# A change to a kernel

A Trainium2 kernel in Tile. Each change is traced through the code before it is run; then its result is given, and at the end why.

## The inputs

From the reference program:

~~~python
D_MODEL = 2048
BATCH = 1
SEQ = 256
DEPTH = 1
CTX_LEN = 256
GRID_W = 64
MIX_W = 2 * D_MODEL
SSD_W = MIX_W // 2
SSD_HEADS = 32
SSD_HEAD_DIM = SSD_W // SSD_HEADS
SSD_GROUPS = 8
SSD_STATE = 128
SSD_CHUNK = 128
CONV_W = 5
MLP_W = MIX_W - SSD_W
MLP_GROUPS = 16
MLP_GROUP_DIM = MLP_W // MLP_GROUPS
MLP_CHUNK = 128
GN = SSD_GROUPS * SSD_STATE
XBC_W = SSD_W + 2 * GN
DT_W = 2 * SSD_HEADS
IN_W = XBC_W + DT_W + SSD_W + 3 * MLP_W
EPS = 1e-6
kernel_name = "hybrid_ssd_chunkmlp_prefix_dit"
_drawn_inputs = setup_inputs
def setup_inputs(seed: int = 0) -> dict:
    key = jax.random.key(seed)
    ks = jax.random.split(key, 20)
    D = D_MODEL
    nrm = jax.random.normal
    x = nrm(ks[0], (BATCH, SEQ, D), jnp.float32)
    c = nrm(ks[1], (BATCH, D), jnp.float32)
    ctx = nrm(ks[2], (BATCH, CTX_LEN, D), jnp.float32)
    c_ctx = nrm(ks[3], (D,), jnp.float32)
    w_ada = nrm(ks[4], (DEPTH, D, 3 * D), jnp.float32) * (0.5 * D ** -0.5)
    b_ada = 0.01 * nrm(ks[5], (DEPTH, 3 * D), jnp.float32)
    g_pre = 1.0 + 0.05 * nrm(ks[6], (DEPTH, D), jnp.float32)
    g_post = 1.0 + 0.05 * nrm(ks[7], (DEPTH, D), jnp.float32)
    w_in = nrm(ks[8], (DEPTH, D, IN_W), jnp.float32) * D ** -0.5
    conv_w = nrm(ks[9], (DEPTH, CONV_W, XBC_W), jnp.float32) * CONV_W ** -0.5
    conv_b = 0.01 * nrm(ks[10], (DEPTH, XBC_W), jnp.float32)
    u_dt = jax.random.uniform(ks[11], (DEPTH, 2, SSD_HEADS), jnp.float32)
    dt0 = jnp.exp(u_dt * (np.log(0.1) - np.log(0.001)) + np.log(0.001))
    dt_bias = dt0 + jnp.log(-jnp.expm1(-dt0))
    a_log = jnp.log(jax.random.uniform(ks[12], (DEPTH, 2, SSD_HEADS), jnp.float32, 1.0, 16.0))
    d_skip = 1.0 + 0.1 * nrm(ks[13], (DEPTH, SSD_HEADS), jnp.float32)
    g_ssd = 1.0 + 0.05 * nrm(ks[14], (DEPTH, SSD_W), jnp.float32)
    g_v = 1.0 + 0.05 * nrm(ks[15], (DEPTH, MLP_W), jnp.float32)
    w_s = nrm(ks[16], (DEPTH, MLP_GROUPS, MLP_CHUNK, MLP_CHUNK), jnp.float32) * (0.5 * MLP_CHUNK ** -0.5)
    b_s = 1.0 + 0.05 * nrm(ks[17], (DEPTH, MLP_GROUPS, MLP_CHUNK), jnp.float32)
    g_mlp = 1.0 + 0.05 * nrm(ks[18], (DEPTH, MLP_W), jnp.float32)
    w_out = nrm(ks[19], (DEPTH, MIX_W, D), jnp.float32) * MIX_W ** -0.5
    return {"x": x, "c": c, "ctx": ctx, "c_ctx": c_ctx, "w_ada": w_ada, "b_ada": b_ada,
            "g_pre": g_pre, "g_post": g_post, "w_in": w_in, "conv_w": conv_w, "conv_b": conv_b,
            "dt_bias": dt_bias, "a_log": a_log, "d_skip": d_skip, "g_ssd": g_ssd, "g_v": g_v,
            "w_s": w_s, "b_s": b_s, "g_mlp": g_mlp, "w_out": w_out}
def setup_inputs(seed=0):
    import zlib
    import numpy as np
    out = dict(_drawn_inputs(seed))
    spreads = {}
    factors = {'ctx': 5.583,
     'c_ctx': 5.269,
     'b_ada': 4.933,
     'g_post': 3.74,
     'conv_b': 8.0,
     'd_skip': 5.914,
     'g_ssd': 5.385,
     'g_v': 8.0,
     'b_s': 6.198,
     'g_mlp': 5.461}
    for name, (base, spread) in spreads.items():
        noise = np.random.default_rng([zlib.crc32(name.encode()), seed]).standard_normal(out[name].shape)
        drawn = base * np.exp(spread * noise) if base else spread * noise
        out[name] = __import__('jax').numpy.asarray(drawn.astype(out[name].dtype))
    for name, factor in factors.items():
        out[name] = (out[name] * factor).astype(out[name].dtype)
    return out
~~~

## The kernel

This version passes the check below. Parts that the changes do not touch are left out, as marked.

~~~python
from contextlib import ExitStack
import concourse.bass as bass
import concourse.tile as tile
from concourse import mybir
from concourse.masks import make_identity
from concourse._compat import with_exitstack
F32 = mybir.dt.float32
F32R = mybir.dt.float32r
BF16 = mybir.dt.bfloat16
AF = mybir.ActivationFunctionType
ALU = mybir.AluOpType
PSUM = bass.MemoryType.PSUM
P = 128
D = 2048
KT = D // P
TOK = 512
EPS = 1e-6
NGRP = 8
FIRST = (0, 1, 2, 3, 12, 13, 15)
REST = tuple(i for i in range(32) if i not in FIRST)
NST = len(FIRST)
WST = 64 + NST * P
WH = 64 + 3 * P
NSING = 4
KD = 12
XROW = ((6, 7, 8, 9), (10, 11, 12, 13, 14), (), (), (), (), (), (15,))
LAST = (-1, 4, 5, 0, 1, 2, 3, 6)
WSSD = (0, 1, 2, 3, 4, 12, 5, 6, 13, 7, 8, 14, 9, 10, 15, 11)
C_BADA, C_GPRE, C_GSSD, C_GMLP, C_BS, C_CW, C_CB, C_GPOST, NPC = 0, 48, 64, 80, 96, 112, 272, 304, 320
def _tile_order():
    order = []
    for g in range(NGRP):
        order += [2 * g, 2 * g + 1, 16 + g, 24 + g]
    return order
@with_exitstack
def tile_hybrid_ssd_mlp(
    ctx: ExitStack,
    tc: tile.TileContext,
    xch: bass.AP,
    xtok: bass.AP,
    ccols: bass.AP,
    crow: bass.AP,
    wada: bass.AP,
    pcols: bass.AP,
    dtp: bass.AP,
    dskip: bass.AP,
    gv: bass.AP,
    wst: bass.AP,
    wxbc: bass.AP,
    wlat: bass.AP,
    wsp: bass.AP,
    wout: bass.AP,
    out: bass.AP,
):
    nc = tc.nc
    ORDER = _tile_order()
    def mkpool(**kw):
        return tc.tile_pool(reuse_waits="tile", **kw)
    cpool = ctx.enter_context(mkpool(name="cpool", bufs=1))
    hpool = ctx.enter_context(mkpool(name="hpool", bufs=1))
    wp = {}
    def load_raw(src, name):
        raw = wp["raw"].tile([P, 2048], F32, tag="raw", name=name)
        nc.sync.dma_start(raw, src)
        return raw
    def split(raw, n, name):
        hi = wp["spl"].tile([P, n], F32R, tag="hi", name=f"hi_{name}")
        lo = wp["spl"].tile([P, n], F32R, tag="lo", name=f"lo_{name}")
        nc.scalar.copy(hi, raw)
        nc.vector.tensor_tensor(lo, raw, hi.bitcast(F32), op=ALU.subtract)
        return hi, lo
    ypad = ctx.enter_context(mkpool(name="ypad", bufs=1, side="right"))
    ypad.tile([P, 120], F32, name="ypad")
    ypool = ctx.enter_context(mkpool(name="ypool", bufs=1, side="right"))
    y = ypool.tile([P, 4, 2, 512], F32, tag="big16", name="y")
    st = ExitStack()
    stx = st.enter_context(mkpool(name="stx", bufs=1, side="right"))
    wp["spl"] = st.enter_context(mkpool(name="spl0", bufs=3, side="right"))
    st2 = st.enter_context(mkpool(name="st2", bufs=2, side="right"))
    st3 = st.enter_context(mkpool(name="st3", bufs=3, side="right"))
    stp = st.enter_context(mkpool(name="stp", bufs=1, side="right"))
    wp["raw"] = st.enter_context(mkpool(name="raw0", bufs=6, side="right"))
    pc = cpool.tile([P, NPC], F32, name="pc")
    nc.scalar.dma_start(pc[:, 0:C_GSSD], pcols[:, 0:C_GSSD])
    ident = cpool.tile([P, P], F32, name="ident")
    make_identity(nc, ident)
    ones = cpool.tile([P, P], F32, name="ones")
    nc.vector.memset(ones, 1.0)
    def tri(pool, name, sgn, strict):
        t = pool.tile([P, P], F32, name=name)
        nc.gpsimd.memset(t, 1.0)
        nc.gpsimd.affine_select(
            out=t, in_=t, pattern=[[sgn, P]], compare_op=ALU.is_gt if strict else ALU.is_ge,
            fill=0.0, base=0, channel_multiplier=-sgn,
        )
        return t
    tri_le = tri(cpool, "tri_le", 1, False)
    tri_ge = tri(cpool, "tri_ge", -1, False)
    tri_lt = tri(cpool, "tri_lt", 1, True)
    tri_gt = tri(cpool, "tri_gt", -1, True)
    dsk = cpool.tile([P, 32], F32, name="dsk")
    hab = stp.tile([P, KT, 2, 2], F32, name="hab")
    bab = stp.tile([P, KT, 2], F32, name="bab")
    nc.vector.tensor_scalar(bab[:, :, 0], pc[:, C_BADA + 16 : C_BADA + 32], 1.0, None, op0=ALU.add)
    nc.vector.tensor_copy(bab[:, :, 1], pc[:, C_BADA : C_BADA + 16])
    gate = cpool.tile([P, 32], F32, name="gate")
    nc.gpsimd.memset(gate, 0.0)
    cpool.tile([P, 64], F32, name="cpad")
    hhi = [hpool.tile([P, TOK], F32R, name=f"hhi{k}") for k in range(KT)]
    hlo = [hpool.tile([P, TOK], F32R, name=f"hlo{k}") for k in range(KT)]
    def mm3(ps, whi, wlo, k, start, stop, lat_only=False):
        s = slice(256, 512) if lat_only else slice(0, 512)
        nc.tensor.matmul(ps, lhsT=whi, rhs=hhi[k][:, s], start=start, stop=False)
        nc.tensor.matmul(ps, lhsT=whi, rhs=hlo[k][:, s], start=False, stop=False)
        nc.tensor.matmul(ps, lhsT=wlo, rhs=hhi[k][:, s], start=False, stop=stop)
    def bc(ap, axis, n):
        u = ap.unsqueeze(axis)
        shp = list(u.shape)
        shp[axis] = n
        return u.to_broadcast(shp)
    def yseg(j):
        return y[:, j % 4, j // 4]
# ... lines 123 to 125 left out
    slot = (1, 2, 0, 3)
# ... lines 127 to 129 left out
    at = yseg(0)[:, 256:512].rearrange("p (t h) -> p t h", t=4)
    fold = yseg(7)[:, 256:320]
    nc.vector.tensor_reduce(fold, ident.rearrange("p (g m) -> p m g", g=2), axis=mybir.AxisListType.X, op=ALU.add)
    acp = ctx.enter_context(mkpool(name="acp", bufs=2, space=PSUM))
    sps = ctx.enter_context(mkpool(name="sps", bufs=6, space=PSUM))
    def spt(shape, name):
        return sps.tile(shape, F32, tag="s", name=name)
    xT = stx.tile([P, KT, TOK], F32, name="xT")
    epsc = stp.tile([P, 1], F32, name="epsc")
    nc.vector.memset(epsc, EPS)
    sc = stp.tile([P, KT, 32], F32, name="sc")
    nc.vector.memset(sc, 0.0)
    sc2 = stp.tile([P, KT, 2], F32, name="sc2")
    nc.sync.dma_start(sc2, ccols)
    sqr = st3.tile([P, WST], F32, tag="wst", name="sqr")[:, 0:512], stp.tile([P, 512], F32, name="sqf")
    cb, cbj = (yseg(2), yseg(3)), yseg(0)
    part = {}
    sel = stp.tile([P, 4, 32], F32, name="sel")
# ... lines 148 to 150 left out
    UNITS = [(kt,) for kt in range(NSING)] + [(m, m + 1) for m in range(NSING, KT, 2)]
    def ada_place(ci):
        if ci < 2 * NSING:
            return ci // 2, 64, 8 * (ci % 2), 8
        return (ci - 2 * NSING) // 4 + NSING, 128, 4 * (ci % 4 - 1), 4
    def ada_load(*cs):
        for ci in cs:
            if ci >= 2 * NSING and ci % 4 == 3:
                ada_load2(ci)
            else:
                ada_raw[ci] = load_raw(wada[ci], f"ada_{ci}")
    ada_ps = {}
    def ada_rows(c):
        u, k0 = c // 2, 8 * (c % 2)
        if k0 == 0:
            ada_ps[u] = spt([P, 512], f"psada{u}")
        ps = ada_ps[u]
        raw = ada_raw.pop(c)
        for kk in range(8):
            g = kk % 4
            nc.tensor.matmul(ps[32 * g : 32 * g + 32, 0:256], lhsT=sc[:, k0 + kk, :], rhs=raw[:, kk * 256 : (kk + 1) * 256],
                             start=k0 == 0 and kk < 4, stop=k0 > 0 and kk >= 4)
    def ada_keep(u):
        cp = st2.tile([P, 256], F32, tag="cp", name=f"adac{u}")
        nc.vector.tensor_copy(cp, ada_ps[u][:, 0:256])
        ada_ps[u] = cp, ada_ps[u][:, 256:260]
    def ada_sum(u):
        cp, pt = ada_ps[u]
        for q in range(2):
            nc.tensor.matmul(pt[:, 2 * q : 2 * q + 2], lhsT=cp[:, q * P : (q + 1) * P], rhs=sel[:, 0, 0:2],
                             start=True, stop=True)
    def ada_one(u):
        pt = ada_ps.pop(u)[1]
        for q in range(2):
            nc.scalar.activation(hab[:, u, q, :], pt[:, 2 * q : 2 * q + 2], AF.Identity, bias=bab[:, u, q : q + 1])
    def ada_mm(ci):
        u, n, k0, nk = ada_place(ci)
        if k0 == 0:
            ada_ps[u] = spt([P, 512], f"psada{u}")
        ps = ada_ps[u]
        raw = ada_raw.pop(ci)
        for kk in range(nk):
            k = k0 + kk
            for g in range(4):
                o = (kk * 4 + g) * n
                nc.tensor.matmul(ps[32 * g : 32 * g + 32, 0:n], lhsT=sc[:, k, :], rhs=raw[:, o : o + n],
                                 start=k == 0, stop=k == (KT if u < NSING else KD) - 1)
    def ada_part(u, i):
        q, v = divmod(i, 2)
        if i == 0:
            part[u] = ada_raw.pop(4 * u - 2 * NSING), st2.tile([P, 4, 2], F32, tag="part", name=f"part{u}")
        raw, acc = part[u]
        nc.vector.scalar_tensor_tensor(cbj, raw[:, q * 512 : (q + 1) * 512], 1.0, cb[v], op0=ALU.mult, op1=ALU.mult,
                                       accum_out=acc[:, q, v : v + 1])
    def ada_bias(u):
        acc = part[u][1]
        m = UNITS[u][0]
        if u == len(UNITS) - 1:
            nc.vector.memset(pc[:, C_GSSD : C_GSSD + 1], 0.0)
            nc.vector.memset(dsk[:, 0:1], 0.0)
        nc.vector.tensor_tensor(acc, acc, bc(bab[:, m : m + 2].rearrange("p k q -> p (k q)"), 2, 2), op=ALU.add)
    def ada_fin(u):
        ps = ada_ps.pop(u)
        n = 64 * len(UNITS[u])
        tr = st2.tile([P, 128], F32, tag="row", name=f"adat{u}")
        nc.vector.transpose(tr[:, 0:n], ps[:, 0:n])
        m = UNITS[u][0]
        b = part.pop(u)[1] if u in part else bc(bab[:, m], 2, 2)
        nc.vector.tensor_tensor(hab[:, m : m + n // 64].rearrange("p k q v -> p (k q) v"),
                                tr[:, 0:n].rearrange("p (q r) -> p q r", r=32)[:, :, 0:2], b, op=ALU.add)
    ET = mybir.EngineType
# ... lines 222 to 224 left out
    def wst_load(kt):
        w = st3.tile([P, WST], F32, tag="wst", name=f"wst{kt}")
        nc.sync.dma_start(w, wst[kt])
        wraw[kt] = w
# ... lines 229 to 231 left out
    def ada_load2(c):
        ada_raw[c] = raw = wp["raw"].tile([P, 2048], F32, tag="raw", name=f"ada_{c}")
        for hf in range(2):
            nc.sync.dma_start(raw[:, hf * 1024 : (hf + 1) * 1024], wada[c][:, hf * 1024 : (hf + 1) * 1024])
    ada_load2(1)
    wraw[0] = st3.tile([P, WST], F32, tag="wst", name="wst0")
# ... lines 238 to 246 left out
    def warm(*ns):
        for n in ns:
            nc.tensor.matmul(psw[:, 0:n], lhsT=ones, rhs=ones[:, 0:1].to_broadcast([P, n]), start=True, stop=True)
    warm(512, 512, 512)
    pcv = [acp.tile([P, 512], F32, tag="acc", name=f"pscb{v}") for v in range(2)]
# ... lines 252 to 276 left out
    rc = stp.tile([P, KT], F32, name="rc")
# ... lines 278 to 286 left out
    for i in range(6):
        psx.append(spt([P, 512], f"psx{i}") if i < 4 else acp.tile([P, 512], F32, tag="acc", name=f"psx{i}"))
# ... lines 289 to 291 left out
    def split_hi(kt, a=0, b=WST):
        if a == 0:
            sp0[kt] = (wp["spl"].tile([P, WST + 64], F32R, tag="hi", name=f"hi_st{kt}"),
                       wp["spl"].tile([P, WST - 64], F32R, tag="lo", name=f"lo_st{kt}"))
        nc.scalar.copy(sp0[kt][0][:, 64 + a : 64 + b], wraw[kt][:, a:b])
    def split_dt(kt):
        hi = sp0[kt][0]
        nc.vector.tensor_tensor(hi[:, 0:64], wraw[kt][:, 0:64], hi[:, 64:P].bitcast(F32), op=ALU.subtract)
    def split_lo(kt, a=64, b=WST):
        hi, lo = sp0[kt]
        nc.vector.tensor_tensor(lo[:, a - 64 : b - 64], wraw[kt][:, a:b], hi[:, 64 + a : 64 + b].bitcast(F32), op=ALU.subtract)
    def scale_x(kt):
        nc.vector.scalar_tensor_tensor(xT[:, kt, :], xT[:, kt, :], pc[:, C_GPRE + kt : C_GPRE + kt + 1], rb,
                                       op0=ALU.mult, op1=ALU.mult)
    def make_h(kt, i):
        t = (hhi[kt], xT[:, kt, :])[i]
        for v, s in enumerate((slice(256, 512), slice(0, 256))):
            nc.scalar.activation(t[:, s], xT[:, kt, s], AF.Identity, bias=hab[:, kt, 1, v : v + 1],
                                 scale=hab[:, kt, 0, v : v + 1])
    def make_hs(kt, i):
        a, b = hab[:, kt, 0], hab[:, kt, 1]
        t = (hhi[kt], xT[:, kt, :])[i]
        nc.scalar.activation(t[:, 256:512], xT[:, kt, 256:512], AF.Identity, bias=b[:, 0:1], scale=a[:, 0:1])
        nc.vector.tensor_scalar(t[:, 0:256], xT[:, kt, 0:256], a[:, 1:2], b[:, 1:2], op0=ALU.mult, op1=ALU.add)
    def make_hl(kt):
        nc.vector.tensor_tensor(hlo[kt], xT[:, kt, :], hhi[kt].bitcast(F32), op=ALU.subtract)
    def dt_tok():
        nc.scalar.copy(zdt, psdt)
        ps = spt([P, 4, 64], "pstok")
        for t in range(4):
            nc.tensor.matmul(ps[:, slot[t], :], lhsT=zdt[:, t * P : (t + 1) * P], rhs=fold, start=True, stop=True)
        nc.vector.tensor_tensor(zt.rearrange("p (t h) -> p t h", t=4), ps, bc(dtc, 1, 4), op=ALU.add)
    def row_steps(kt):
        m = [("m", i) for i in range(-1, NST)]
# ... lines 326 to 356 left out
    STEPS = {"a": ada_mm, "f": ada_fin, "v": lambda ui: ada_part(*ui), "b": ada_bias, "r": ada_rows, "x": scale_x, "e": make_hl, "s": lambda ni: make_hs(*ni), "k": ada_keep, "g": ada_sum, "o": ada_one,
             "h": lambda ni: make_h(*ni), "c": split_hi, "c1": lambda n: split_hi(n, 0, WH), "c2": lambda n: split_hi(n, WH), "d": split_dt, "l": split_lo,
             "l1": lambda n: split_lo(n, 64, WH), "l2": lambda n: split_lo(n, WH)}
    def dt_mm(kt, low):
        nc.tensor.matmul(psdt, lhsT=sp0[kt][0][:, 0:P], rhs=(hhi, hlo)[low][kt], start=kt == 0 and not low,
                         stop=kt == KT - 1 and bool(low))
    def step(kt, what, i):
        if what in STEPS:
            STEPS[what](i)
        elif what == "z":
            nc.vector.tensor_copy(zq[i], psx[4 + i])
        elif what == "t":
            dt_tok()
        elif i < 0:
            dt_mm(kt, 0)
            if kt == KT - 1:
                dt_mm(kt, 1)
        elif what == "w":
            dt_mm(kt, 1)
        elif what in "pq":
            whi, wlo = sp0[kt]
            wh = whi[:, (i + 1) * P : (i + 2) * P]
            if what == "p":
                nc.tensor.matmul(psx[i], lhsT=wh, rhs=hhi[kt], start=kt == 0, stop=False)
                nc.tensor.matmul(psx[i], lhsT=wlo[:, i * P : (i + 1) * P], rhs=hhi[kt], start=False, stop=False)
            else:
                nc.tensor.matmul(psx[i], lhsT=wh, rhs=hlo[kt], start=False, stop=False)
        else:
            whi, wlo = sp0[kt]
            mm3(psx[i], whi[:, (i + 1) * P : (i + 2) * P], wlo[:, i * P : (i + 1) * P], kt,
                kt == 0 and i < 6, kt == KT - 1 and i != 3, ORDER[FIRST[i]] >= 24)
    split_hi(0, 0, WH)
    scale_x(0)
# ... lines 390 to 399 left out
    for kt in range(KT):
        cs = (2 * kt + 6, 2 * kt + 7) if kt + 3 < KT else ()
        q = 0 if kt < NSING - 2 or kt % 2 else 2
        ada_load(*cs[:q])
        if kt < KT - 2:
            wst_load(kt + 2)
        ada_load(*cs[q:])
        for what, i in row_steps(kt):
            step(kt, what, i)
        if kt == KT - 3:
            nc.sync.dma_start(dtc, dtp[0:1].partition_broadcast(P))
# ... lines 411 to 419 left out
    cv1 = cvs.enter_context(mkpool(name="cv1", bufs=1))
    cv2 = cvs.enter_context(mkpool(name="cv2", bufs=2))
    cv3 = cvs.enter_context(mkpool(name="cv3", bufs=3))
    stream = [wxbc[i] for i in range(len(REST))] + [wlat[i] for i in range(64)]
    stream += [wout[16 + j] for j in range(16)] + [wout[j] for j in WSSD]
    hold = {2 * (len(stream) - 16 + n) + hf: 4 * (j - 12) + 2 * hf
# ... lines 426 to 428 left out
    def load_to(n):
        while pos[0] < min(n, len(stream)):
            raws[pos[0]] = load_raw(stream[pos[0]], f"w{pos[0]}")
            pos[0] += 1
    def raw_half(u):
        load_to(u // 2 + 3)
        return raws[u // 2][:, (u % 2) * 1024 : (u % 2 + 1) * 1024]
    def split_hi(u):
        raw = raw_half(u)
        hi = wp["spl"].tile([P, 1024], F32R, tag="hi", name=f"hi_w{u}")
        nc.scalar.copy(hi, raw)
        halves[u] = (hi, None)
    def split_lo(u):
        hi = halves[u][0]
        lo = wp["spl"].tile([P, 1024], F32R, tag="lo", name=f"lo_w{u}")
        nc.vector.tensor_tensor(lo, raw_half(u), hi.bitcast(F32), op=ALU.subtract)
        halves[u] = (hi, lo)
    def split_to(n):
        while pos[1] < min(n, 2 * len(stream)):
            u = pos[1]
            raw = raw_half(u)
            if u in hold:
                for q in range(2):
                    rq, t = raw[:, q * 512 : (q + 1) * 512], hold[u] + q
                    nc.scalar.copy(hhi[t], rq)
                    nc.vector.tensor_tensor(hlo[t], rq, hhi[t].bitcast(F32), op=ALU.subtract)
            else:
                halves[u] = split(raw, 1024, f"w{u}")
            pos[1] += 1
    def half(u):
        if pos[1]:
            split_to(u + 4)
        else:
            later(0.1, lambda: split_hi(u + 3))
            later(1.4, lambda: split_lo(u + 3))
        return halves.pop(u)
# ... lines 465 to 467 left out
    def later(dt, fn):
        queue.append((now[0] + dt, seq[0], fn))
        seq[0] += 1
    def pump(dt=0.0, flush=False):
        now[0] += dt
        while True:
            due = [q for q in queue if flush or q[0] <= now[0]]
            if not due:
                return
            q = min(due)
            queue.remove(q)
            q[2]()
    done = {}
    def conv_tile(i, src, d0, ds):
# ... lines 482 to 486 left out
        T = {}
        def tap0():
            if ch < 16:
                o = cv3.tile([P, n], F32, tag="xs", name=f"xbc{i}")
            else:
                o = cv2.tile([P, n], F32, tag="cs" if lat else "bs", name=f"xbc{i}")
            nc.scalar.activation(o, src, AF.Identity, bias=pc[:, C_CB + i : C_CB + i + 1], scale=cw[:, 2:3])
            T["o"] = o
        def taps():
# ... lines 496 to 498 left out
            for k in (0, 1, 3, 4):
                s = k - 2
                parts = [(o4, src4, 64)]
                if not lat:
                    parts.append((o[:, 0:256], src[:, 0:256], 256))
                for (a, z, w) in parts:
                    o0, o1 = max(0, -s), w - max(0, s)
                    ao = a[..., o0:o1]
                    zi = z[..., o0 + s : o1 + s]
                    nc.vector.scalar_tensor_tensor(ao, zi, cw[:, k : k + 1], ao, op0=ALU.mult, op1=ALU.add)
        def silu():
            nc.scalar.activation(T["o"], T["o"], AF.Silu)
            done[i] = T["o"]
        later(d0, tap0)
        later(d0 + 0.9, taps)
        later(d0 + ds, silu)
    dtt = cv1.tile([P, 4, 64], F32, name="dtt")
    ed = cv1.tile([P, 384], F32, name="ed")
    acol = yseg(7)[:, 384:512].rearrange("p (a h) -> p a h", a=4)
    arow = yseg(6)[0:32].rearrange("p (a q) -> p a q", a=4)
    acs = drp.tile([32, 4 * P], F32, name="acs")
    eu = ed.rearrange("p (u h) -> p u h", h=32)
    def wctx(t, d):
        return eu[:, 4 + t if d == 0 else t]
    def wlt(d):
        return eu[:, 3 - d]
    eac = ed[:, 192:320].rearrange("p (c d h) -> p c d h", c=2, d=2)
    eat = ed[:, 320:384].rearrange("p (d h) -> p d h", d=2)
    def dt_all():
        nc.scalar.activation(A, A, AF.Exp)
        nc.vector.scalar_tensor_tensor(e, zt, -1.0, zt, op0=ALU.mult, op1=ALU.min)
        split_hi(0)
        nc.scalar.activation(e, e, AF.Exp)
        split_lo(0)
        split_hi(1)
        nc.vector.tensor_scalar(s1, e, 2.0, None, op0=ALU.add)
        nc.vector.reciprocal(s1, s1)
        split_hi(2)
        nc.vector.tensor_tensor(s1, s1, e, op=ALU.mult)
        nc.vector.tensor_tensor(s2, s1, s1, op=ALU.mult)
        nc.vector.tensor_scalar(pl, s2, 2.0 / 15.0, None, op0=ALU.mult)
        split_lo(1)
        for m in (13, 11, 9, 7, 5, 3):
            nc.vector.scalar_tensor_tensor(pl, pl, 2.0 / m, s2, op0=ALU.add, op1=ALU.mult)
        nc.vector.scalar_tensor_tensor(pl, pl, 2.0, s1, op0=ALU.add, op1=ALU.mult)
        nc.vector.scalar_tensor_tensor(dtt.rearrange("p t h -> p (t h)"), zt, 0.0, pl, op0=ALU.max, op1=ALU.add)
        nc.vector.scalar_tensor_tensor(at, dtt, -1.0, bc(A, 1, 4), op0=ALU.mult, op1=ALU.mult)
        split_lo(2)
    def dt_decay():
        psd = spt([P, 384], "psd")
        pu = psd.rearrange("p (u h) -> p u h", h=32)
        a8 = at.rearrange("p t (d h) -> p (t d) h", d=2)
        terms = [
            (tri_lt, slice(0, 3), slice(3, 8, 2)),
            (tri_gt, slice(3, 6), slice(0, 5, 2)),
            (ones, slice(1, 5, 3), slice(3, 5)),
            (tri_le, slice(6, 9, 2), slice(0, 7, 6)),
            (tri_ge, slice(7, 10, 2), slice(1, 8, 6)),
            (ones, slice(10, 12), slice(0, 8, 7)),
        ]
        for n, (m, dst, src) in enumerate(terms):
            nc.tensor.matmul(pu[:, dst, :], lhsT=m, rhs=a8[:, src, :], start=n == 0, stop=n == len(terms) - 1)
        nc.scalar.activation(ed, psd, AF.Exp)
    def dt_weights():
        d8 = dtt.rearrange("p t (d h) -> p (t d) h", d=2)
        nc.vector.tensor_tensor(eu[:, 0:3], eu[:, 0:3], d8[:, 3:8:2], op=ALU.mult)
        nc.vector.tensor_tensor(eu[:, 3:6], eu[:, 3:6], d8[:, 0:5:2], op=ALU.mult)
    def dt_rows():
        psa = spt([32, 4, P], "psa")
        for d in range(2):
            for c in range(2):
                nc.tensor.matmul(psa[:, d * 2 + c, :], lhsT=at[:, 3 * c, d * 32 : (d + 1) * 32],
                                 rhs=tri_le if d == 0 else tri_ge, start=True, stop=True)
        nc.scalar.copy(arow, psa)
    def dt_out():
        nc.gpsimd.dma_start(acs, arow.rearrange("h a q -> h (a q)"))
        row_load(0)
    def dt_cols():
        pst = spt([P, 4, 32], "pst")
        for a in range(4):
            nc.tensor.transpose(pst[:, a, :], arow[:, a, :], ident[0:32, 0:32])
        nc.scalar.mul(acol, pst, -1.0)
    rows_ = {}
    def row_load(g):
        if g >= NGRP:
            return
        R = cv1.tile([P, 4, 2, 2, P], F32, tag="R", name=f"R{g}")
        nc.gpsimd.dma_start(R.rearrange("p h d c q -> p (h d c q)"),
                            acs[4 * g : 4 * g + 4, :].rearrange("h x -> (h x)").unsqueeze(0).partition_broadcast(P))
        rows_[g] = R
    gs_ = {}
    def hp(ap):
        return ap.rearrange("p (h q) -> p h q", h=4)
    def by_pe(g, what):
        return g == 0 or g == NGRP - 1 and what != "x0"
    def turn(T, src, nm):
        nc.vector.transpose(T.rearrange("p (b g c) -> p g b c", b=4, g=4), src.rearrange("p (g b c) -> p g b c", g=4, b=4))
        D = drt.tile([64, 1024], F32, tag="D", name=f"D{nm}")
        nc.sync.dma_start(D.rearrange("(b g a) (i c) -> (a i) (b g) c", b=4, g=4, c=32),
                            T.rearrange("p (u c) -> p u c", c=32))
        return D
    def turned(dst, D):
        for b in range(4):
            nc.sync.dma_start(dst[32 * b : 32 * b + 32].rearrange("p (u c) -> p u c", c=32),
                                D[16 * b : 16 * b + 16, :].rearrange("u (i c) -> i u c", c=32))
    def ssd_x(g, xi):
        S = gs_.setdefault(g, {})
        if xi == 0:
            S["xk"] = cv2.tile([P, 2, 4, P], F32, tag="xk", name=f"xk{g}")
        xt = done.pop(4 * g + xi)
        if not by_pe(g, f"x{xi}"):
            T = cv2.tile([P, 512], F32, tag="tt", name=f"tx{g}{xi}")
            S["Dx", xi] = turn(T, xt, f"x{g}{xi}")
            return
        p = spt([P, 4, P], f"ptx{g}{xi}")
        for t in range(4):
            nc.tensor.transpose(p[:, t, :], xt[:, t * P : (t + 1) * P], ident)
        S["ptx", xi] = p
    def ssd_xc(g, xi):
        xk = gs_[g]["xk"][:, xi]
        if by_pe(g, f"x{xi}"):
            nc.scalar.copy(xk, gs_[g]["ptx", xi])
        else:
            turned(xk.rearrange("p t c -> p (t c)"), gs_[g]["Dx", xi])
    def xtok_(g, t):
        return gs_[g]["xk"][:, :, t].rearrange("p x (h q) -> p x h q", h=2)
    def hx(ap):
        return ap.rearrange("p (x h q) -> p x h q", x=2, h=2)
    def hb(ap):
        return bc(ap.rearrange("p (x h) -> p x h", x=2), 3, 64)
    def ssd_w(g):
        S = gs_[g]
        h4 = slice(4 * g, 4 * g + 4)
        xw = cv1.tile([P, 2, 2, 256], F32, tag="xw", name=f"xw{g}")
        for t in range(2):
            for d in range(2):
                nc.gpsimd.tensor_tensor(hx(xw[:, t, d, :]), xtok_(g, t), hb(wctx(t, d)[:, h4]), op=ALU.mult)
        S["xw"] = xw
    def ssd_wl(g):
        h4 = slice(4 * g, 4 * g + 4)
        xl = cv1.tile([P, 2, 256], F32, tag="xl", name=f"xl{g}")
        for d in range(2):
            nc.gpsimd.tensor_tensor(hx(xl[:, d, :]), xtok_(g, 2 + d), hb(wlt(d)[:, h4]), op=ALU.mult)
        gs_[g]["xl"] = xl
    def ssd_b(g):
        bt = done[4 * g + 2]
        S = gs_.setdefault(g, {})
        S["bk"] = cv1.tile([P, 4, P], F32, tag="bk", name=f"bk{g}")
        if not by_pe(g, "b"):
            T = cv2.tile([P, 512], F32, tag="tt", name=f"tb{g}")
            S["Db"] = turn(T, bt, f"b{g}")
            return
        p = spt([P, 4, P], f"ptb{g}")
        for t in range(4):
            nc.tensor.transpose(p[:, t, :], bt[:, t * P : (t + 1) * P], ident)
        S["ptb"] = p
    def ssd_bc(g):
        bk = gs_[g]["bk"]
        if by_pe(g, "b"):
            nc.scalar.copy(bk, gs_[g]["ptb"])
        else:
            turned(bk.rearrange("p t c -> p (t c)"), gs_[g]["Db"])
    def ssd_d(g, c, h2):
        R = rows_[g]
        for h in (h2, h2 + 1):
            for d in range(2):
                nc.scalar.activation(R[:, h, d, c, :], R[:, h, d, c, :], AF.Identity,
                                     bias=acol[:, 2 * d + c, 4 * g + h : 4 * g + h + 1])
    def ssd_min(g, c):
        R = rows_[g]
        if c == 0:
            gs_.setdefault(g, {})["E"] = cv1.tile([P, 2, 4, P], F32, tag="E", name=f"E{g}")
        nc.vector.tensor_tensor(gs_[g]["E"][:, c], R[:, :, 0, c, :], R[:, :, 1, c, :], op=ALU.min)
        if c == 1:
            later(12 if g == 4 else 0, lambda: row_load(g + 1))
    def ssd_e(g):
        E = gs_[g]["E"]
        nc.scalar.activation(E, E, AF.Exp)
    def plan_d(d0, g, step):
        if g < NGRP:
            for n in range(4):
                later(d0 + n * step, lambda n=n: ssd_d(g, n // 2, 2 * (n % 2)))
    def plan_e(d0, g):
        if g < NGRP:
            later(d0, lambda: ssd_min(g, 0))
            later(d0 + 0.7, lambda: ssd_min(g, 1))
            later(d0 + 2, lambda: ssd_e(g))
    def ssd_cb(g):
        S = gs_[g]
        bt, ct = done[4 * g + 2], done[4 * g + 3]
        pcb = spt([P, 2, P], f"pcb{g}")
        for c in range(2):
            nc.tensor.matmul(pcb[:, c, :], lhsT=bt[:, 256 + c * P : 384 + c * P], rhs=ct[:, c * P : (c + 1) * P],
                             start=True, stop=True)
        S["pcb"] = pcb
    def ssd_cbm(g):
        S = gs_[g]
        cbf = cv1.tile([P, 2, P], F32, tag="cbf", name=f"cbf{g}")
        cbb = cv1.tile([P, 2, P], F32, tag="cbb", name=f"cbb{g}")
        nc.vector.tensor_tensor(cbb, S["pcb"], bc(tri_ge, 1, 2), op=ALU.mult)
        nc.vector.tensor_tensor(cbf, S["pcb"], bc(tri_le, 1, 2), op=ALU.mult)
        S["cbf"], S["cbb"] = cbf, cbb
    def ssd_states(g):
        S = gs_[g]
        bk, xw, xl = S["bk"], S["xw"], S["xl"]
        psc = spt([P, 2, 256], f"psc{g}")
        for t in range(2):
            nc.tensor.matmul(psc, lhsT=bk[:, t, :], rhs=xw[:, t], start=t == 0, stop=t == 1)
        psl = spt([P, 2, 256], f"psl{g}")
        for d in range(2):
            nc.tensor.matmul(psl[:, d, :], lhsT=bk[:, 2 + d, :], rhs=xl[:, d, :], start=True, stop=True)
        S["psc"], S["psl"] = psc, psl
    def ssd_hc(g):
        S = gs_[g]
        S["hs"] = cv1.tile([P, 2, 2, 256], F32, tag="hs", name=f"hs{g}")
        nc.scalar.copy(S["hs"].rearrange("p c d x -> p (c d) x")[:, 0:4:3, :], S["psc"])
    def ssd_hd(g):
        hs, h4 = gs_[g]["hs"], slice(4 * g, 4 * g + 4)
        for d in range(2):
            c = 1 - d
            nc.gpsimd.tensor_tensor(hp(hs[:, c, d, :]), hp(hs[:, 1 - c, d, :]), bc(eat[:, d, h4], 2, 64), op=ALU.mult)
    def ssd_hl(g):
        S = gs_[g]
        for d in range(2):
            hd = S["hs"][:, 1 - d, d, :]
            nc.vector.tensor_tensor(hd, S["psl"][:, d, :], hd, op=ALU.add)
    def ssd_mb(g, c):
        S = gs_[g]
        M = cv1.tile([P, 4, P], F32, tag="M", name=f"M{g}{c}")
        nc.gpsimd.tensor_tensor(M, bc(S["cbb"][:, c, :], 1, 4),
                                bc(dtt[:, 3 * c, 32 + 4 * g : 36 + 4 * g], 2, P), op=ALU.mult)
        S["M"] = M
    def ssd_m(g, c):
        S = gs_[g]
        E, M = S["E"], S["M"]
        for h in range(4):
            nc.vector.scalar_tensor_tensor(M[:, h, :], S["cbf"][:, c, :], dtt[:, 3 * c, 4 * g + h : 4 * g + h + 1],
                                           M[:, h, :], op0=ALU.mult, op1=ALU.add)
        nc.vector.tensor_tensor(E[:, c], M, E[:, c], op=ALU.mult)
    def yg(g, c):
        return y[:, g // 2, c, (g % 2) * 256 : (g % 2 + 1) * 256]
    def ssd_sk(g):
        for c in range(2):
            nc.gpsimd.tensor_tensor(hx(yg(g, c)), xtok_(g, 2 + c), hb(dsk[:, 4 * g : 4 * g + 4]), op=ALU.mult)
    def ssd_o(g):
        S = gs_[g]
        ct, hs = done[4 * g + 3], S["hs"]
        S["pso"] = [spt([P, 2, 256], f"pso{g}{c}") for c in range(2)]
        for c in range(2):
            nc.tensor.matmul(S["pso"][c], lhsT=ct[:, c * P : (c + 1) * P], rhs=hs[:, c], start=True, stop=True)
    def ssd_yo(g, c):
        S = gs_[g]
        h4 = slice(4 * g, 4 * g + 4)
        yo = cv1.tile([P, 2, 256], F32, tag=f"yo{c}", name=f"yo{g}{c}")
        nc.vector.tensor_tensor(yo.rearrange("p d (h q) -> p d h q", h=4),
                                S["pso"][c].rearrange("p d (h q) -> p d h q", h=4),
                                bc(eac[:, c, :, h4], 3, 64), op=ALU.mult)
        S["yo", c] = yo
    def ssd_ya(g, c):
        yo = gs_[g]["yo", c]
        for d in range(2):
            nc.gpsimd.tensor_tensor(yg(g, c), yg(g, c), yo[:, d, :], op=ALU.add)
    def ssd_yd(g):
        S = gs_[g]
        E, xk = S["E"], S["xk"]
        ps = spt([P, 2, 2, P], f"psy{g}")
        for c in range(2):
            for q in range(2):
                for hh in range(2):
                    h = 2 * q + hh
                    nc.tensor.matmul(ps[64 * hh : 64 * hh + 64, c, q, :], lhsT=xk[:, q, 2 + c, hh * 64 : (hh + 1) * 64],
                                     rhs=E[:, c, h, :], start=True, stop=True)
        S["psy"] = ps
    def ssd_yc(g):
        S = gs_[g]
        S["yc"] = cv1.tile([P, 2, 2, P], F32, tag="M", name=f"yc{g}")
        if by_pe(g, "y"):
            nc.scalar.copy(S["yc"], S["psy"])
        else:
            S["Dy"] = turn(S["yc"].rearrange("p c q k -> p (c q k)"), S["psy"].rearrange("p c q k -> p (c q k)"), f"y{g}")
    def ssd_yt(g):
        S = gs_[g]
        if not by_pe(g, "y"):
            S["pty"] = cv1.tile([P, 2, 2, P], F32, tag="yo0", name=f"yz{g}")
            turned(S["pty"].rearrange("p c q k -> p (c q k)"), S["Dy"])
            return
        S["pty"] = spt([P, 2, 2, P], f"pty{g}")
        for c in range(2):
            for q in range(2):
                nc.tensor.transpose(S["pty"][:, c, q, :], S["yc"][:, c, q, :], ident)
    def ssd_yf(g):
        ya = y[:, g // 2, :, (g % 2) * 256 : (g % 2 + 1) * 256]
        nc.vector.tensor_tensor(ya, ya, gs_[g]["pty"].rearrange("p c q k -> p c (q k)"), op=ALU.add)
    LAND = 4.5
    def plan_tile(i, src, d0=0.0, ds=5.2, tx=7.0, tw=1.5, late=0.0, td=0.0):
        g, r = divmod(i, 4)
        conv_tile(i, src, d0, ds)
        lx, lb, ly = (0.7 if by_pe(g, w) else LAND for w in (f"x{r}", "b", "y"))
        if lx == LAND:
            tw = max(tw, 2 * LAND + 3)
        if lb == LAND:
            late = max(late, 17.0 if i == 15 else 14.0)
        if r < 2:
            later(d0 + tx, lambda: ssd_x(g, r))
            later(d0 + tx + lx, lambda: ssd_xc(g, r))
        if r == 1:
            late_w = lx == LAND
            later(d0 + tx + tw, lambda: ssd_w(g))
            later(d0 + tx + tw + (3 if late_w else 0), lambda: ssd_wl(g))
            later(d0 + tx + tw + (6 if late_w else 3), lambda: ssd_sk(g))
        if r == 2:
            later(d0 + tx, lambda: ssd_b(g))
            later(d0 + tx + lb, lambda: ssd_bc(g))
        if r == 3:
            d0 += late
            for t, fn in [(6, ssd_cb), (6, ssd_states), (6.9, ssd_cbm), (7.6, lambda g: ssd_mb(g, 0)), (8, ssd_hc),
                          (8.7, ssd_hd), (9.4, ssd_hl), (9.5, lambda g: ssd_m(g, 0)), (11.2, lambda g: ssd_mb(g, 1)),
                          (12, ssd_o), (12.2, lambda g: ssd_m(g, 1)), (13.9, lambda g: ssd_yo(g, 0)),
                          (14.5, lambda g: ssd_yo(g, 1)), (14.7, lambda g: ssd_ya(g, 0)), (15.3, lambda g: ssd_ya(g, 1)),
                          (16 + td, ssd_yd), (16.9 + td, ssd_yc),
                          (16.9 + td + (1.7 if ly < 1 else LAND + 3), ssd_yt), (18.6 + td + (0.7 if ly < 1 else 2 * LAND + 6), ssd_yf)]:
                later(d0 + t, lambda fn=fn: fn(g))
            plan_d(d0 + 11, g + 1, 1.5)
            plan_e(d0 + 17, g + 1)
    dt_all()
    later(7.5, dt_rows)
    later(8, dt_decay)
    later(8.1, dt_out)
    later(9, dt_weights)
    later(9.2, dt_cols)
    later(2.5, lambda: nc.scalar.copy(zq[2], psx[6]))
    plan_tile(0, psx[0], 5, ds=7.5, tx=9.5)
    plan_tile(1, psx[1], 12.5, ds=8.5, tx=12.3)
    plan_tile(2, psx[2], 23.5, ds=7.5, tx=11.5)
    plan_tile(3, psx[3], 29, ds=5, late=2)
    plan_d(17, 0, 1.3)
    plan_e(22.5, 0)
    plan_tile(12, zq[0], 63, ds=7, tx=9)
    plan_tile(13, zq[1], 80, ds=7, tx=12.5)
    for n, i in enumerate(REST):
        lat = ORDER[i] >= 24
        ps = acp.tile([P, 256 if lat else 512], F32, tag="acc", name=f"psx{i}")
        for hf in range(2):
            whi, wlo = half(2 * n + hf)
            for kk in range(8):
                k = 8 * hf + kk
                w = slice(kk * P, (kk + 1) * P)
                mm3(ps, whi[:, w], wlo[:, w], k, k == 0, k == KT - 1, lat)
                if kk % 2:
                    pump(0.65 if lat else 1.3)
        if i < 8:
            plan_tile(i, ps, ds=7, tx=11.5 if i == 4 else 9, tw=12, late=10)
        else:
            plan_tile(i, ps, td=1.3 if i < 12 else 0)
        if i == 14:
            plan_tile(15, zq[2], 8, late=10)
    ssq = cpool.tile([P, 3, 2, 4], F32, name="ssq")
    rr = cpool.tile([P, 3, 2], F32, name="rr")
    def rms(i):
        nc.vector.tensor_reduce(rr[:, i, :], ssq[:, i], axis=mybir.AxisListType.X, op=ALU.add)
        nc.vector.tensor_scalar(rr[:, i, :], rr[:, i, :], 1.0 / D, EPS, op0=ALU.mult, op1=ALU.add)
        nc.scalar.activation(rr[:, i, :], rr[:, i, :], AF.Sqrt)
        nc.vector.reciprocal(rr[:, i, :], rr[:, i, :])
    lt = ExitStack()
    gs = ExitStack()
    L_ = {}
    def open_lat():
        cvs.close()
        L_["big"] = ctx.enter_context(mkpool(name="big", bufs=2, side="right"))
        L_["lt2"] = lt.enter_context(mkpool(name="lt2", bufs=2))
        gsp = gs.enter_context(mkpool(name="gsp", bufs=1))
        L_["vt"] = L_["big"].tile([P, 4, 2, 512], F32, tag="b16", name="vt")
        L_["cb2"] = gsp.tile([P, D], F32, name="cb2")
        L_["junk2"] = gsp.tile([P, D], BF16, name="junk2")
        nc.gpsimd.dma_start(L_["cb2"], crow.partition_broadcast(P))
        nc.scalar.activation(L_["cb2"], L_["cb2"], AF.Silu)
    def gate_tile(j):
        raw = load_raw(wada[2 * KT + j], f"gate{j}")
        nc.vector.scalar_tensor_tensor(L_["junk2"], raw, 1.0, L_["cb2"], op0=ALU.mult, op1=ALU.mult,
                                       accum_out=gate[:, j : j + 1])
    def gate_bcast():
        gs.close()
        gp = ctx.enter_context(mkpool(name="gp", bufs=1, side="right"))
        G = gp.tile([P, D], F32, name="G")
        L_["G"] = G
        nc.vector.tensor_tensor(gate[:, 0:16], gate[:, 0:16], pc[:, C_BADA + 32 : C_BADA + 48], op=ALU.add)
        nc.vector.tensor_tensor(gate[:, 0:16], gate[:, 0:16], pc[:, C_GPOST : C_GPOST + 16], op=ALU.mult)
        gt = gp.tile([P, 32], F32, name="gt")
        nc.vector.transpose(gt, gate)
        row = drp.tile([16, P], F32, name="grow")
        for a in range(4):
            nc.gpsimd.dma_start(row[:, 32 * a : 32 * a + 32], gt[32 * a : 32 * a + 16])
        nc.gpsimd.dma_start(G, row.rearrange("j p -> (j p)").unsqueeze(0).partition_broadcast(P))
    def lat_t(kind, j4):
        src = (L_["vt"] if kind == 2 else y)[:, j4]
        T = L_["lt2"].tile([P, 1024], F32, tag="gw", name=f"T{kind}{j4}").rearrange("p (u c) -> p u c", c=P)
        for tk in range(2):
            nc.vector.transpose(T[:, 4 * tk : 4 * tk + 4].rearrange("p u c -> p (u c)"), src[:, tk])
        dst = src.rearrange("p t (j c) -> p (t j) c", c=P)
        for a in range(4):
            for b in range(4):
                nc.gpsimd.dma_start(dst[32 * b : 32 * b + 32, :, 32 * a : 32 * a + 32],
                                    T[32 * a : 32 * a + 32, :, 32 * b : 32 * b + 32])
    def lat_split(kind, j):
        src = (L_["vt"] if kind == 2 else y)[:, j // 4, :, (j % 4) * P : (j % 4 + 1) * P]
        if j % 4 == 0:
            L_["gc"] = L_["lt2"].tile([P, 4], F32, tag="gc", name=f"gc{kind}{j}")
            gcol = (C_GMLP if kind == 2 else C_GSSD) + j
            nc.vector.tensor_copy(L_["gc"], halves[max(halves)][0][:, 0:4].bitcast(F32))
            nc.vector.tensor_copy(L_["gc"], pc[:, gcol : gcol + 4])
        if kind == 2:
            hi, lo = hhi[j][:, 0:256], hlo[j][:, 0:256]
        else:
            hi, lo = L_["yah"][:, j, :], L_["yal"][:, j, :]
        hi, lo = (t.rearrange("p (t c) -> p t c", t=2) for t in (hi, lo))
        gc = L_["gc"][:, j % 4 : j % 4 + 1]
        nc.scalar.mul(hi, src, gc)
        nc.vector.scalar_tensor_tensor(lo, src, gc, hi.bitcast(F32), op0=ALU.mult, op1=ALU.subtract)
    def lat_v(j4, pa):
        for tk in range(2):
            nc.scalar.copy(L_["vt"][:, j4, tk], pa[tk])
            sqj = L_["lt2"].tile([P, 512], BF16, tag="sqj", name=f"sqv{j4}{tk}")
            nc.scalar.activation(sqj, pa[tk], AF.Square, accum_out=ssq[:, 0, tk, j4 : j4 + 1])
        if j4 == 3:
            rms(0)
    def lat_vn(j4):
        cols = slice(j4 * 512, (j4 + 1) * 512)
        gw = L_["lt2"].tile([P, 1024], F32, tag="gw", name=f"gw{j4}")
        gvb, ws = gw[:, 0:512], gw[:, 512:1024].rearrange("p (g q) -> p g q", g=4)
        nc.gpsimd.dma_start(gvb, gv[:, cols].partition_broadcast(P))
        nc.gpsimd.dma_start(ws, wsp[:, 4 * j4 : 4 * j4 + 4, :])
        for tk in range(2):
            vb = L_["vt"][:, j4, tk]
            nc.vector.scalar_tensor_tensor(vb, vb, rr[:, 0, tk : tk + 1], gvb, op0=ALU.mult, op1=ALU.mult)
        L_["ws"] = ws
    def lat_sg(j4):
        ws = L_["ws"]
        L_["sg"] = []
        for tk in range(2):
            p = spt([P, 512], f"psg{j4}{tk}")
            for gi in range(4):
                g = 4 * j4 + gi
                nc.tensor.matmul(p[:, gi * P : (gi + 1) * P], lhsT=ws[:, gi, :],
                                 rhs=L_["vt"][:, j4, tk, gi * P : (gi + 1) * P], start=True, stop=True)
            L_["sg"].append(p)
    def lat_u(j4, pa):
        for tk in range(2):
            ub = L_["lt2"].tile([P, 512], F32, tag="uz", name=f"ub{j4}{tk}")
            nc.scalar.copy(ub, pa[tk])
            p = L_["sg"][tk]
            for gi in range(4):
                g = 4 * j4 + gi
                s = slice(gi * P, (gi + 1) * P)
                nc.vector.scalar_tensor_tensor(L_["vt"][:, j4, tk, s], p[:, s],
                                               pc[:, C_BS + g : C_BS + g + 1], ub[:, s], op0=ALU.add, op1=ALU.mult)
    def lat_z(kind, j4, pa):
        src = (L_["vt"] if kind == 2 else y)[:, j4]
        if kind == 3 and j4 == 0:
            L_["yah"] = L_["big"].tile([P, KT, 256], F32R, tag="b16", name="yah")
            L_["yal"] = L_["big"].tile([P, KT, 256], F32R, tag="b16", name="yal")
        for tk in range(2):
            sz = L_["lt2"].tile([P, 512], F32, tag="uz", name=f"sz{kind}{j4}{tk}")
# ... lines 961 to 963 left out
            sqj = L_["lt2"].tile([P, 512], BF16, tag="sqj", name=f"sq{kind}{j4}{tk}")
            nc.scalar.activation(sqj, tb, AF.Square, accum_out=ssq[:, kind - 1, tk, j4 : j4 + 1])
        if j4 == 3:
            rms(kind - 1)
    base = 2 * len(REST)
    for blk in range(16):
        kind, j4 = divmod(blk, 4)
        if blk == 0:
            pa = [acp.tile([P, 512], F32, tag="acc", name="pa00"), spt([P, 512], "pa01")]
        elif blk % 2 == 0:
            pa = [acp.tile([P, 512], F32, tag="acc", name=f"pa{blk}{tk}") for tk in range(2)]
# ... lines 975 to 979 left out
        for u in range(8):
            whi, wlo = half(base + blk * 8 + u)
            for kk in range(2):
# ... lines 983 to 989 left out
                pump(1.3)
            if blk == 0 and u == 7:
                pump(flush=True)
                man.close()
                pos[1] = max(halves) + 1
                open_lat()
            if 1 <= blk < 9 and u % 4 == 1:
                gate_tile((blk - 1) * 2 + u // 4)
        if kind == 0:
# ... lines 999 to 1010 left out
    def oproj(hf, banks, order):
        live = {}
        for (j, tk, b) in order:
            u = base + hf * 32 + 2 * (WSSD.index(j) if hf else j) + b // 2
            if u not in live:
                live[u] = half(u)
            whi, wlo = live[u]
# ... lines 1018 to 1023 left out
            nc.tensor.matmul(p, lhsT=yh[:, t], rhs=wlo[:, w], start=False, stop=False)
            nc.tensor.matmul(p, lhsT=yl[:, t], rhs=whi[:, w], start=False, stop=hf == 0 and j == 15)
            pump(0.68)
    def ofinish(tk, b, c0=0, n=512, own=None):
        t = slice(tk * P, (tk + 1) * P)
        p = bk1[tk * 4 + b][:, c0 : c0 + n] if own is None else own
        for j in range(12, 16):
            wh, wl = (h[4 * (j - 12) + b][:, c0 : c0 + n] for h in (hhi, hlo))
            nc.tensor.matmul(p, lhsT=yah[:, j, t], rhs=wh, start=own is not None and j == 12, stop=False)
            nc.tensor.matmul(p, lhsT=yah[:, j, t], rhs=wl, start=False, stop=False)
            nc.tensor.matmul(p, lhsT=yal[:, j, t], rhs=wh, start=False, stop=j == 15)
    plain = [(j, tk, b) for j in range(16) for b2 in (0, 2) for tk in range(2) for b in (b2, b2 + 1)]
    bk0 = [acp.tile([P, 512], F32, tag="acc", name=f"pm{i}") if i < 2 else spt([P, 512], f"pm{i}") for i in range(8)]
# ... lines 1037 to 1041 left out
    ob = ypool.tile([P, 2, D], F32, tag="big16", name="ob")
    oss = op1.tile([P, 2, 5], F32, name="oss")
    ro = op1.tile([P, 2], F32, name="ro")
# ... lines 1045 to 1047 left out
    bk1 = [acp.tile([P, 512], F32, tag="acc", name=f"pq{i}") if i < 2 else spt([P, 512], f"pq{i}") for i in range(8)]
# ... lines 1049 to 1052 left out
    epso = op1.tile([P, 2], F32, name="epso")
# ... lines 1054 to 1056 left out
    def o_add(p, tk, c0, n):
        o = ob[:, tk, c0 : c0 + n]
        nc.vector.scalar_tensor_tensor(o, p, rr[:, 2, tk : tk + 1], o, op0=ALU.mult, op1=ALU.add)
    def o_sq(tk, i, c0, n):
        sqj = op2.tile([P, 512], BF16, tag="sqo", name=f"sqo{tk}{i}")
        nc.scalar.activation(sqj[:, 0:n], ob[:, tk, c0 : c0 + n], AF.Square, accum_out=oss[:, tk, i : i + 1])
    def o_gate(tk, c0, n):
        b, q = divmod(c0, 512)
        if q == 0:
            ogs[tk, b] = op2.tile([P, 512], F32, tag="og", bufs=5, name=f"og{tk}{b}")
        nc.vector.tensor_tensor(ogs[tk, b][:, q : q + n], ob[:, tk, c0 : c0 + n], L_["G"][:, c0 : c0 + n], op=ALU.mult)
    def o_sum(tk, b):
        o_add(bk1[tk * 4 + b], tk, 512 * b, 512)
        o_sq(tk, b, 512 * b, 512)
        o_gate(tk, 512 * b, 512)
    def o_rec(tk):
        nc.vector.reciprocal(ro[:, tk : tk + 1], ro[:, tk : tk + 1])
    def o_out(tk, b, q):
        cs = slice(b * 512, (b + 1) * 512)
        xb = xf[tk][:, cs]
        nc.vector.scalar_tensor_tensor(xb, ogs[tk, b], ro[:, tk : tk + 1], xb, op0=ALU.mult, op1=ALU.add)
        q.dma_start(out[tk * P : (tk + 1) * P, cs], xb)
# ... lines 1079 to 1082 left out
    pr = acp.tile([P, 512], F32, tag="acc", name="pr")[:, 0:256]
# ... lines 1084 to 1110 left out
    dg = op1.tile([P, P], F32, name="dg")
# ... lines 1112 to 1119 left out
_INS = ["xch", "xtok", "ccols", "crow", "wada", "pcols", "dtp", "dskip", "gv", "wst", "wxbc", "wlat", "wsp", "wout"]
_OUTS = [((256, 2048), "float32")]
def _layout(i):
# ... lines 1123 to 1153 left out
    xbc = wk[:, :, :4096].reshape(KT, P, 32, P)[:, :, order]
    a["wst"] = np.concatenate([wk[:, :, 4096:4160], xbc[:, :, list(FIRST)].reshape(KT, P, NST * P)], axis=2)
    a["wxbc"] = xbc[:, :, list(REST)].transpose(2, 1, 0, 3).reshape(len(REST), P, D)
    cols = {"z": 4160, "u": 6208, "v": 8256, "m": 10304}
    blocks = []
# ... lines 1159 to 1165 left out
def kernel(**inputs):
# ... lines 1167 to 1174 left out
    for name in _INS:
        a = _np.ascontiguousarray(laid[name])
        arrays[f"in_{name}_dram"] = a
        args.append(nc.dram_tensor(f"in_{name}_dram", a.shape, _mybir.dt.from_np(a.dtype), kind="ExternalInput").ap())
    for n, (shape, dtype) in enumerate(_OUTS):
        dt = _mybir.dt.from_np(_np.dtype(dtype))
        args.append(nc.dram_tensor(f"out_{n}_dram", shape, dt, kind="ExternalOutput").ap())
# ... lines 1182 to 1186 left out
~~~

## The check

Each version is built for the chip and then run in the instruction-level simulator with its race detector on. The run must end, and the outputs must be finite and agree with the reference within bounds. A version can fail by a data race, a semaphore race, a deadlock, NaN or inf, wrong values, a read of memory that it has not written, or a refusal by the build. The simulator fills memory that was never written with NaN and refuses most reads of bytes that still belong to an earlier tile. Tile gives a tile its slot at its first write; tiles of one tag take their slots in the order in which the code first writes them, while other ready work may be reordered; a deadlock over slots is found when the kernel is built.

## Change 1, to the kernel above

~~~diff
--- before.py
+++ after.py
@@ -17,7 +17,7 @@
 EPS = 1e-6
 NGRP = 8
 FIRST = (0, 1, 2, 3, 12, 13, 15)
-REST = tuple(i for i in range(32) if i not in FIRST)
+REST = tuple(i for i in range(28) if i not in FIRST) + (30, 28, 29, 31)
 NST = len(FIRST)
 WST = 64 + NST * P
 WH = 64 + 3 * P
@@ -590,7 +590,7 @@
     def hp(ap):
         return ap.rearrange("p (h q) -> p h q", h=4)
     def by_pe(g, what):
-        return g == 0 or g == NGRP - 1 and what != "x0"
+        return what != "x0" if g == 0 else g == NGRP - 1 and what in ("x1", "y")
     def turn(T, src, nm):
         nc.vector.transpose(T.rearrange("p (b g c) -> p g b c", b=4, g=4), src.rearrange("p (g b c) -> p g b c", g=4, b=4))
         D = drt.tile([64, 1024], F32, tag="D", name=f"D{nm}")
@@ -796,7 +796,7 @@
         lx, lb, ly = (0.7 if by_pe(g, w) else LAND for w in (f"x{r}", "b", "y"))
         if lx == LAND:
             tw = max(tw, 2 * LAND + 3)
-        if lb == LAND:
+        if lb == LAND and g < NGRP - 1:
             late = max(late, 17.0 if i == 15 else 14.0)
         if r < 2:
             later(d0 + tx, lambda: ssd_x(g, r))
@@ -849,7 +849,7 @@
         if i < 8:
             plan_tile(i, ps, ds=7, tx=11.5 if i == 4 else 9, tw=12, late=10)
         else:
-            plan_tile(i, ps, td=1.3 if i < 12 else 0)
+            plan_tile(i, ps, td=1.3 if i < 12 else 0, tx=13.0 if i == 30 else 7.0)
         if i == 14:
             plan_tile(15, zq[2], 8, late=10)
     ssq = cpool.tile([P, 3, 2, 4], F32, name="ssq")
~~~

### Trace

1. The hunks in order.
 - `REST` becomes the old list below 28 followed by 30, 28, 29, 31. It drives `wxbc`, `stream` and the REST loop.
 - `by_pe`: g=0 "x0" moves from a PE transpose to `turn`/`turned` (tags "tt", "D", "xk"). g=7 "b" moves likewise (tags "tt", "D", "bk"). g=7 "x1" and "y" stay on PE.
 - `late`: the g=7 chain gets no added delay.
 - `tx`: 13.0 for tile 30.

2. `REST` length: 28-7=21, plus 4 is 25, as before, so `base = 2 * len(REST)` holds. Do weights follow the new order? The layout line reads `xbc[:, :, list(REST)]`, and the loop enumerates the same tuple with `half(2 * n + hf)`. `conv_tile` is called with i, and its printed bias column is `C_CB + i`; its omitted lines are not guessed at. `ORDER[30]`=23 gives a 512-wide tile, and `ORDER[31]`=31 is the latent one, still last.

3. Clock. A full tile pumps 8×1.3=10.4 and a latent one 8×0.65=5.2. With T27=0: T30=10.4, T28=20.8, T29=31.2, T31=36.4. T31 matches the old order.

4. g=7 B path: is `bk` ready before `ssd_states(7)`? `silu` of tile 30 falls at 15.6, `ssd_b(7)` at 23.4, `ssd_bc(7)` at 27.9. `ssd_cb` and `ssd_states` run at 36.4+6=42.4. `done[30]` exists at 23.4, and `done[31]` at 41.6. Closed by those times.

5. "bk" has one slot. `ssd_states(6)` reads bk6 at 14+6=20. The first write of bk7 is in `turned` at 27.9, after that read in program order, so for this slot the sync queue waits on earlier PE work. `ssd_b`'s `tile()` call takes no slot.

6. "bs" has two slots. xbc30 is first written at 10.4. xbc22's last read, `ssd_cb(5)`, is at T23+20 with T23=-36.4, i.e. -16.4. xbc26 holds the other slot until 20. No wait points forward.

7. g=7 x path: `ssd_x(7,0)` at 27.8 creates xk, `ssd_xc` at 32.3, `ssd_x(7,1)` at 38.2, its copy at 38.9, `ssd_w` and `ssd_wl` at 39.7. All precede states at 42.4. `gs_.setdefault` covers `ssd_b` coming first. `ssd_sk(7)` at 42.7 precedes `ssd_ya` at 51.1. xk5's last reader was `ssd_yd(5)` at -6.4.
 `ssd_sk(7)` overwrites `acol` (second half of `yseg(7)`). `ssd_d(7)` reads it at 25 to 29.5, so the overwrite is still later.

8. DRAM tag "D": could a write wait on a read queued behind it on sync? Intervals: tb7 23.4–27.9, tx70 27.8–32.3, Dy6 30.9–38.4. At most two are open. The `drt` depth is in an omitted line. In the earlier groups, though, unchanged code already opens two: Dy of group g-1 spans 30.9–38.4 while tx{g}1 spans 27.8–32.3. The new overlap is no deeper. tb7 is read before Dy6 is written, so three are never open at once.

9. Other one-slot tags between g=6 and g=7. M: yc6 written and consumed by `turn` at 30.9, while M70 comes at 44. yo0: pty6 is read by `ssd_yf(6)` at 47.6, and yo70 is written at 50.3. E7 (from 31) follows `ssd_yd(6)` at 30. T31 did not move and g=7 `late` stays 0 thanks to the `g < NGRP - 1` guard, so these equal the old times.

10. g=0 x0: plan d0=5, tx=9.5. `ssd_x` runs at 14.5; tap0 of tile 0 at 5 and silu at 12.5 come before. `turn` transposes SBUF xbc0 on VectorE into "tt", then DMAs to D; `turned` writes xk0 at 19. `ssd_w(0)` runs at 12.5+12.3+1.5=26.3, since x1 stays PE with lx=0.7. `tw` is widened only for i=0, where r==0 ignores it. xbc0's "xs" slot is needed by xbc5 at 20.8 and is released by the read at 14.5. D is read at 19, before tx10 at 21.9.

11. Operands: `turn` and `turned` already run on identical [128,512] SBUF tiles for groups 1 to 6, and D is 64×1024=65536=128×512 elements. PSUM use only falls: ptx00 and ptb7 vanish, so the "s" tag has fewer tiles. No new tile tag adds space.

12. Sync queue: new D transfers wait on VectorE transposes of earlier-traced silu outputs. Raw loads r = u//2+2 are called while half u of raw r-2 is in use, so their place is unchanged.

13. Weighing: no fault found. The riskiest access is `turned` into bk7, closed by `ssd_bc` at 27.9 lying between `ssd_states(6)` at 20 and `ssd_states(7)` at 42.4, with tile dependencies doing the waits. The remaining doubt is the unseen `drt` depth. The forecast is a pass.

Verdict before the run: it passes the check (chance of passing: 91 in 100).

### Result

The version passed the check. It also gave the right result on a Trainium2 chip.

## Why change 1 passed

A near version deadlocked:

~~~text
DeadlockException: Deadlock detected!
Tile w12_2460 (needed by I-2461, InstDMACopy from kernel.py::64) is waiting for a slot of tag 'raw' of pool 'rawp' (bufs=4); all of that tag's slots are held by w10_2236, w11_2369, w8_1977, w9_2116.
Tile yo10_2271 (needed by I-2272, InstTensorTensor from kernel.py::753) is waiting for a slot of tag 'yo0' of pool 'cv1' (bufs=1); all of that tag's slots are held by yz0_2139.
Tile psx14_2399 (needed by I-2400, InstMatmult from kernel.py::113) is waiting for a slot of tag 'acc' of pool 'acp' (bufs=2); all of that tag's slots are held by psx10_2159, psx11_2315.
[cut]
~~~

From that version to this one:

~~~diff
--- before.py
+++ after.py
@@ -591,5 +591,5 @@
         return ap.rearrange("p (h q) -> p h q", h=4)
     def by_pe(g, what):
-        return what in ("x1", "b") if g == 0 else g == NGRP - 1 and what in ("x1", "y")
+        return what != "x0" if g == 0 else g == NGRP - 1 and what in ("x1", "y")
     def turn(T, src, nm):
         nc.vector.transpose(T.rearrange("p (b g c) -> p g b c", b=4, g=4), src.rearrange("p (g b c) -> p g b c", g=4, b=4))
~~~

The easiest place to break is the one-slot tag "yo0" of `cv1`, shared by `yo{g}0` and, when `by_pe(g, "y")` is false, by `yz{g}`. In the passing version `return what != "x0" if g == 0` keeps group 0's "y" on the PE. `pty` is then a PSUM tile, and `ssd_yf(0)` is queued at 31+18.6+0.7 = 50.3.

The near version's `what in ("x1", "b")` omits "y". `ssd_yt` then puts `yz0` in "yo0", and `ssd_yf(0)` moves to 31+18.6+15 = 64.6. Tile 7 is planned at 36.4 with late 14, so `ssd_yo(1, 0)` is queued at 50.4+13.9 = 64.3, just before it. The write of `yo10` needs the slot that only the later `ssd_yf(0)` releases, and both are VectorE instructions.

The message says this directly: `yo10_2271` waits for 'yo0', held by `yz0_2139`. The waits of `w12` and `psx14` are likely consequences. That a tile takes its slot at its first write comes from the check's text; that VectorE cannot take `ssd_yf(0)` first comes from the kernel's `tc.manual_schedule`, which keeps its instructions in written order here.

For g=6 to 7 the same tag holds: `ssd_yf(6)` at 47.6, `yo70` at 50.3.

The trace in hindsight. Right. Step 9 comes closest: it tests "yo0" between groups 6 and 7, and 47.6 before 50.3 recounts correctly. Step 1 states that for g=0 only "x0" moves, which leaves `yz0` out of "yo0"; the trace did not compute that group's 50.3 against 64.3. Step 8 left the depth of `drt` open, and step 2 rests on omitted `conv_tile` lines; the pass settles both for this build, and the right result on the chip agrees.

To carry over. When a transpose moves from the PE to the DMA round trip, list the one-slot tags its result then occupies and compare the queue time of the last read with that of the next group's first write in that tag, group 0 with its own delays included.
